# A change to a kernel

A Trainium2 kernel in raw Bass. Each change is traced through the code before it is run; then its result is given, and at the end why.

## The inputs

From the reference program:

~~~python
D_MODEL = 1024
BATCH = 1
SEQ = 512
DEPTH = 2
CONV_DIM = 512
CONV_WIDTH = 3
RET_HEADS = 4
RET_HEAD_DIM = 128
RET_DIM = RET_HEADS * RET_HEAD_DIM
GLA_HEADS = 4
GLA_KEY_HEAD_DIM = 64
GLA_VAL_HEAD_DIM = 128
GLA_KEY_DIM = GLA_HEADS * GLA_KEY_HEAD_DIM
GLA_VAL_DIM = GLA_HEADS * GLA_VAL_HEAD_DIM
GLA_GATE_RANK = 16
GLA_GATE_TAU = 16.0
N_BRANCHES = 3
CHUNK = 64
D_FF = (((8 * D_MODEL + 2) // 3 + 255) // 256) * 256
ROPE_BASE = 10000.0
EPS = 1e-6
IN_COLS = 3 * CONV_DIM + 4 * RET_DIM + 2 * GLA_KEY_DIM + 2 * GLA_VAL_DIM + GLA_GATE_RANK + N_BRANCHES * D_MODEL
DEPTH_2 = 1
HEAD_DIM = 64
D_MIX = D_MODEL
N_HEADS_A = (D_MIX // 2) // HEAD_DIM
N_KV_A = 2
N_HEADS_B = (D_MIX // 2) // HEAD_DIM
DILATED_CONFIGS = ((128, 1), (512, 4), (2048, 16))
Q_BLOCK = 128
GRID_W = 64
ROPE_THETA = 10000.0
D_FF_2 = 2816
NEG_INF = -1e30
A_Q = N_HEADS_A * HEAD_DIM
A_KV = N_KV_A * HEAD_DIM
B_QKV = N_HEADS_B * HEAD_DIM
QKV_COLS = A_Q + 2 * A_KV + 3 * B_QKV
def setup_inputs(seed=0):
    out = dict(first_inputs(seed))
    for name, value in second_inputs(seed + 1).items():
        if name != "x":
            out[name + "_2"] = value
    return out
def setup_inputs(seed=0):
    import zlib
    import numpy as np
    out = dict(_drawn_inputs(seed))
    spreads = {}
    factors = {'ffn1_pre_g_2': 7.795,
     'ffn1_post_g_2': 8.0,
     'mix_pre_g_2': 4.294,
     'mix_post_g_2': 21.3,
     'q_norm_g_2': 8.0,
     'k_norm_g_2': 8.0,
     'ffn2_pre_g_2': 36.863,
     'ffn2_post_g_2': 51.389}
    for name, (base, spread) in spreads.items():
        noise = np.random.default_rng([zlib.crc32(name.encode()), seed]).standard_normal(out[name].shape)
        drawn = base * np.exp(spread * noise) if base else spread * noise
        out[name] = __import__('jax').numpy.asarray(drawn.astype(out[name].dtype))
    for name, factor in factors.items():
        out[name] = (out[name] * factor).astype(out[name].dtype)
    return out
~~~

## The kernel

This version passes the check below. Parts that the changes do not touch are left out, as marked.

~~~python
import math
from contextlib import ExitStack
import numpy as np
import concourse.bass as bass
from concourse import mybir
F32 = mybir.dt.float32
F32R = mybir.dt.float32r
I32 = mybir.dt.int32
U32 = mybir.dt.uint32
ACT = mybir.ActivationFunctionType
ALU = mybir.AluOpType
AX = mybir.AxisListType
CONSTS = 16 * 4
EXP_LN = "natural_log_exp_and_others"
P = 128
T = 512
TT = T // P
D = 1024
KD = D // P
LAYERS = 2
EPS = 1e-6
CONV, RET, GKEY, GVAL, RANK = 512, 512, 256, 512, 16
HEADS = 4
DFF = 2816
FT = DFF // P
HD = 64
NEG = -1e30
LEVELS = (1, 128, 64, 32, 16, 8, 4, 2, 256, 512)
MASKED = LEVELS[1:8]
HALF = P // 2
Q_IN = 6
Q_S = 4
TH = T // 2
LAG = 2
# ... lines 35 to 41 stand in the diff
AHEAD = RING - 1
N_HEAD = 40
N_GATE = 12
# ... lines 45 to 61 left out
P_CONV, P_RETGN, P_GLAGN, P_BA, P_WGA = 32, 44, 48, 52, 54
N_PAR = P_WGA + KD * RANK
H_FIRST, H_F1POST, H_MPRE, H_MPOST, H_F2PRE, H_F2POST, H_QN, H_KN = 0, 8, 16, 24, 32, 40, 48, 49
# ... lines 65 to 72 stand in the diff
    def n(self, p):
        return self.quads * 4 + (self.s + p)
    def slot(self, p):
# ... lines 76 to 82 left out
class Outs:
    def __init__(self, quads, s=0):
        self.quads, self.s = quads, s
    def bank(self, e):
        return (self.s + e) % 4
    def uses(self, e):
        return self.quads + (self.s + e) // 4
# ... lines 90 to 92 left out
    def __init__(self, sem, per, credit=0):
        self.sem, self.per, self.credit = sem, per, credit
    def upto(self, inst, n):
        return inst * self.per + (self.credit + n)
class Use:
    def __init__(self, mem, drained, filled, n):
# ... lines 99 to 105 stand in the diff
        if h >= 1:
            layer += [(f"out{3 + h}", 7)]
        if h >= 2:
            layer += [(f"var{2 + h}", 6)]
    layer += [("out7", 7), ("var6", 6), ("var7", 6), ("post0a", 7), ("post0b", 7), ("pre1", 7), ("post1a", 7), ("post1b", 7)]
# ... lines 111 to 115 left out
    for key, b in layer:
        table[key] = (b, used[b])
# ... lines 118 to 120 left out
    for key, b in second:
        table[key] = (b, used[b])
        used[b] += 1
    return table, per
def build(nc, dram):
    ctx = ExitStack()
    with ctx:
        top = [(nc.sbuf_base + 127) // 128 * 128]
        def place(name, shape, dt=F32, offset=None):
            size = 4 * math.prod(shape[1:])
            if offset is None:
                offset = top[0]
                top[0] += (size + 31) // 32 * 32
                assert top[0] <= nc.sbuf_usable_end, name
            return nc.alloc_sbuf_tensor_at(name, shape, dt, offset=offset)
# ... lines 136 to 138 left out
        u_lo = place("u_lo", [P, KD, T], F32R)
        raw = place("raw", [P, RAW, BLK])
        w_hi = place("w_hi", [P, RING, BLK], F32R)
        w_lo = place("w_lo", [P, RING, BLK], F32R)
        sq_consts = place("sq_consts", [P, N_SQ, P])
        gla_masks = place("gla_masks", [P, len(MASKED), HALF])
        ret_cos = place("ret_cos", [P, T])
        ret_sin = place("ret_sin", [P, T])
        r = place("r", [P, T])
        r_tm = place("r_tm", [P, TT])
        acc = place("acc", [P, T])
        par_all = place("par_all", [P, LAYERS, N_PAR])
        par = place("par", [P, N_PAR])
        par2 = place("par2", [P, N_PAR2])
        inv_freq = place("inv_freq", [P, 1])
        wa2_all = place("wa2_all", [2 * RANK, LAYERS, GKEY])
        wa2 = place("wa2", [2 * RANK, GKEY])
        v_sum = place("v_sum", [P, TT, HEADS])
# ... lines 157 to 163 stand in the diff
        KB = 1024
        place("arena", [P, 88 * KB // 4])
        def region(name, shape, kb, dt=F32):
            assert kb * KB + 4 * math.prod(shape[1:]) <= 88 * KB, name
            return place(name, shape, dt, arena + int(kb * KB))
        sq_x = region("sq_x", [P, KD, T], 0)
        mix_out = region("mix_out", [P, KD, T], 0)
        ffn_out = place("ffn_out", [P, KD, T], F32, u_hi_at)
# ... lines 172 to 174 left out
        s_diag = region("s_diag", [P, HEADS, T], 16)
        s_off = region("s_off", [P, HEADS, 768], 24)
        g_v = region("g_v", [P, TT, GVAL], 36)
        ga_t = region("ga_t", [2 * RANK, T], 44)
        hn_r = region("hn_r", [P, 2, T], 44)
        g_cum = region("g_cum", [P, 2, T], 48)
# ... lines 181 to 188 stand in the diff
        c_b = region("c_b", [P, T], 79)
        z_b = region("z_b", [P, 2, T], 81)
        rot_in = region("rot_in", [P, 2, T], 48)
        rot_s = region("rot_s", [P, 2, T], 52)
        y_b = region("y_b", [P, HEADS, T], 48)
        y_c = region("y_c", [P, HEADS, T], 56)
        r_q = region("r_q", [P, HEADS, T], 64)
        r_k = region("r_k", [P, HEADS, T], 72)
        r_v = region("r_v", [P, TT, RET], 80)
        ret_mask = region("ret_mask", [P, HEADS, T], 36)
# ... lines 199 to 239 left out
        ps = [ctx.enter_context(nc.psum_tensor(f"bank{b}", [P, T], F32)) for b in range(8)]
# ... lines 241 to 259 left out
        drained = [sem(f"drained{b}") for b in range(8)]
        filled = [sem(f"filled{b}") for b in range(8)]
        def ev(name, per, credit=0):
            return Event(sem(name), per, credit)
# ... lines 264 to 268 left out
        r_done = ev("r_done", 3)
        out_sq = ev("out_sq", KD + 1)
        t_done = ev("t_done", 2 * (KD - 1))
        half_done = ev("half_done", 1)
# ... lines 273 to 289 stand in the diff
        y_hi = ev("y_hi", 12)
        y_lo = ev("y_lo", 12)
# ... lines 292 to 322 left out
        def side(key, li=None):
            b, n = side_table[key]
            return Use(ps[b], drained[b], filled[b], n if li is None else li * side_per[b] + n)
# ... lines 326 to 340 left out
        def pe_block(pe, bl, p, ou, e, in_hi, in_lo, k0=0, kn=KD, first=True, last=True, each_k=None):
# ... lines 342 to 345 left out
            for k in range(kn):
# ... lines 347 to 349 left out
                mm = three(ps[b][:, :], w_hi[:, s, w], w_lo[:, s, w], in_hi[:, k0 + k, :], in_lo[:, k0 + k, :],
# ... lines 351 to 379 left out
        def pe_sums_pre(pe, key, s, li=None):
# ... lines 381 to 384 left out
        def pe_sums_half(pe, key, s, hf, paired, li=None):
# ... lines 386 to 421 left out
        def pe_down_end(pe, bl, p, ou, e, key, s, li=None):
# ... lines 423 to 443 left out
        def pe_project_end(pe, bl, p, ou, e, in_hi, in_lo, key, s, li=None):
# ... lines 445 to 461 left out
        def pe_sums_tm(pe, key, li=None):
# ... lines 463 to 490 left out
        def act_rsqrt(act, key, li=None, half=False):
# ... lines 492 to 498 left out
        def act_rsqrt_half(act, key, hf, li=None, half=False):
# ... lines 500 to 543 left out
        def act_rsqrt_tm(act, key, li=None):
# ... lines 545 to 639 left out
        def pe_ffn(pe, s, f, bl, ou, pre, post, li=None, more=True):
# ... lines 641 to 664 left out
        def act_ffn(act, s, f, bl, ou, pre, post, li=None, half=False, next_gains=None):
# ... lines 666 to 690 left out
        def dve_ffn(dve, s, f, bl, ou, post_gains, next_gains=None):
            def up(j):
                b, o = turn(bl, ou, j, N_UP, N_UP)
                for i in range(2):
                    if not isinstance(j, int) or i > 0:
                        dve_split(dve, b, 2 * i + AHEAD)
                    else:
                        dve_split(dve, b, 1 + AHEAD)
                        dve.wait_ge(r_done.sem, r_done.upto(s, 1))
# ... lines 700 to 708 left out
                    dve.wait_ge(drained[o.bank(2 * i + 1)], o.uses(2 * i + 1) + 2)
# ... lines 710 to 717 left out
            for m in range(KD - 1):
                for q in range(3):
                    dve_split(dve, b1, 3 * m + q + AHEAD)
# ... lines 721 to 735 stand in the diff
            return slice(HD * (h % 2), HD * (h % 2) + HD)
        def tok(i, n=1):
            return slice(i * P, (i + n) * P)
# ... lines 739 to 746 left out
        def dilated_part(j):
            h, pair = j % 2, slice(j // 2 % 2 * 2, j // 2 % 2 * 2 + 2)
            of, lo, st = (d_q, d_q_lo, d_q_st) if j < 4 else (d_k, d_k_lo[h], d_k_st)
            rows = head_rows(h)
            return of[rows, pair, :], lo[rows, pair, :], st[h][rows, pair, :]
# ... lines 752 to 756 left out
        def _(sp):
# ... lines 758 to 760 left out
            def load(bl, p, col, size):
                if isinstance(col, int):
                    src = dram["weights"][:, col:col + size]
                else:
                    src = dram["weights"][:, bass.ds(sp.snap(col), size)]
# ... lines 766 to 778 left out
            with sp.Fori(0, LAYERS) as li:
                bl, col = Blocks(li * (N_LAYER // 4)), li * COLS_LAYER
                for i in range(N_HEAD):
                    load(bl, i, col + i * BLK, BLK)
                    if i == RV + 3:
                        src = side("out3", li)
                        sp.wait_ge(src.drained, src.n + 2)
                        sp.dma_start(ret_mask[:, :, :], dram["ret_mask"]).then_inc(masks_in, 16)
                with sp.Fori(0, GATE_TURNS) as j:
                    at = N_HEAD * BLK
                    for i in range(N_GATE):
                        size = BLK if i % 2 == 0 else BLK // 2
# ... lines 791 to 800 left out
            for i in range(N_QKV + KD):
# ... lines 802 to 805 left out
                if 12 <= i < 17:
# ... lines 807 to 809 left out
                    for h in range(2):
                        rows, other = head_rows(h), head_rows(1 - h)
                        sp.dma_start(st[h][other].bitcast(F32), (lo[h][rows] if j < 4 else st[h][rows]).bitcast(F32)).then_inc(dense_stacked, 16)
                if i == N_QKV + AHEAD + RAW - 1:
# ... lines 814 to 816 left out
                    for h in range(2):
                        rows, other = head_rows(h), head_rows(1 - h)
                        sp.dma_start(d_q_st[h][other].bitcast(F32), d_q_lo[rows, :, :].bitcast(F32)).then_inc(dilated_stacked, 16)
                        sp.dma_start(d_k_st[h][other].bitcast(F32), d_k_st[h][rows].bitcast(F32)).then_inc(dilated_stacked, 16)
            ffn(bl.on(N_QKV + KD), col + (N_QKV + KD) * BLK)
            for i in range(2 * KD):
                k, cols = K_ORDER[i % KD], token_half(i // KD)
                sp.wait_ge(x_ready.sem, x_ready.upto(7, i + 1))
                sp.dma_start(dram["out"][:, k, cols], x[:, k, cols]).then_inc(stored, 16)
            sp.wait_ge(stored, 16 * 2 * KD)
        @block.gpsimd
        def _(pool):
            credits = [(lo_split, RAW), (block_done, RING)] + [(d, 1) for d in drained]
            for i, (free, n) in enumerate(credits):
                nc.gpsimd.memset(wait_cell[:, i:i + 1], 0.0).then_inc(free, n)
            nc.gpsimd.memset(warm_r[:, :].bitcast(F32), 0.0).then_inc(warm_set, 1)
            for i in range(X_PARTS):
                pool.wait_ge(x_in[i], 16)
                c = len(credits) + i
                last = KD if i == X_PARTS - 1 else 0
# ... lines 837 to 851 stand in the diff
                    pool.wait_ge(rot_c.sem, rot_c.upto(li, i + 1))
                    nc.gpsimd.tensor_tensor(to, to, rot_s[:, i % 2, :], ALU.add).then_inc(rot_y.sem, 1)
# ... lines 854 to 856 left out
            for i in range(13):
                to, e, tab = rope_tile(i)
                if i < 5:
                    pool.wait_ge(q_n.sem, q_n.upto(0, i + 1))
                else:
                    pool.wait_ge(drained[ou.bank(e)], ou.uses(e) + 2)
                nc.gpsimd.tensor_tensor(to, q_in[:, i % Q_IN, :], rope_tab[:, tab, :], ALU.mult).then_inc(rope_c.sem, 1)
                pool.wait_ge(rope_z.sem, rope_z.upto(0, i + 1))
                pool.wait_ge(rope_c.sem, rope_c.upto(0, i + 1))
                nc.gpsimd.tensor_tensor(to, to, q_s[:, i % Q_S, :], ALU.add).then_inc(rope_y.sem, 1)
            pool.wait_ge(dense_stacked, 160)
            pool.wait_ge(rope_y.sem, 13)
            for h in range(2):
                nc.gpsimd.memset(d_k_lo[h][head_rows(1 - h), :, :].bitcast(F32), 0.0).then_inc(dilated_cleared, 1)
            for j in range(8):
                of, lo, st = dilated_part(j)
                pool.wait_ge(qk_hi.sem, 10 + j + 1)
# ... lines 874 to 909 stand in the diff
                def add(kt, qt, n, s, first=False, last=False):
                    return nc.tensor.matmul(use.mem[:, tok(qt, n)], g_v[:, kt, tok(h)], s, start=first, stop=last)
                for i in range(TT):
                    add(i, i, 1, s_diag[:, h, tok(i)], i == 0)
                add(0, 1, 1, s_off[:, h, 0:128])
                add(2, 3, 1, s_off[:, h, 128:256])
                add(0, 2, 2, s_off[:, h, 256:512])
                add(1, 2, 2, s_off[:, h, 512:768], last=True).then_inc(use.filled, 1)
            def ret_scores(h, li):
# ... lines 919 to 921 left out
                nc.tensor.matmul(use.mem[:, :], r_k[:, h, tok(0)], r_q[:, h, :], start=True, stop=True).then_inc(use.filled, 1)
                use = side(f"s{h}1", li)
                pe.wait_ge(use.drained, use.n + 1)
                nc.tensor.matmul(use.mem[:, 0:384], r_k[:, h, tok(1)], r_q[:, h, tok(1, 3)], start=True, stop=True)
                nc.tensor.matmul(use.mem[:, 384:512], r_k[:, h, tok(3)], r_q[:, h, tok(3)], start=True, stop=True).then_inc(use.filled, 1)
                use = side(f"s{h}2", li)
                pe.wait_ge(use.drained, use.n + 1)
                nc.tensor.matmul(use.mem[:, 0:256], r_k[:, h, tok(2)], r_q[:, h, tok(2, 2)], start=True, stop=True).then_inc(use.filled, 1)
            def ret_out(h, li):
                for i in range(3):
                    src = side(f"s{h}{i}", li)
# ... lines 933 to 938 left out
                for kt, a, b in ((0, 0, 512), (1, 512, 896), (2, 896, 1152), (3, 1152, 1280)):
                    mm = nc.tensor.matmul(use.mem[:, tok(kt, TT - kt)], r_v[:, kt, tok(h)], s[:, a:b], start=kt == 0, stop=kt == 3)
# ... lines 941 to 946 left out
            def layer(li):
# ... lines 948 to 959 left out
                for k in range(KD):
                    nc.tensor.matmul(use.mem[:, :], ga_w[:, k, :], u_hi[:, k, :], start=k == 0, stop=False)
                    mm = nc.tensor.matmul(use.mem[:, :], ga_w[:, k, :], u_lo[:, k, :], start=False, stop=k == KD - 1)
                mm.then_inc(use.filled, 1)
                pe_values(pe, bl, GV, ou, GV)
                src = side("ga", li)
                pe.wait_ge(src.drained, src.n + 2)
                pe.wait_ge(par_done.sem, par_done.upto(li, 2))
                for t in range(2):
# ... lines 969 to 983 stand in the diff
                        gla_out(i - 1, li)
                    if 2 <= i <= 5:
                        head_var(i - 2, li)
                pe_values(pe, bl, RV, ou, RV)
                for h in range(HEADS):
# ... lines 989 to 1082 left out
            def weigh(u):
# ... lines 1084 to 1089 left out
                src = side(f"pt{u}")
# ... lines 1091 to 1094 left out
                for j in range(TT):
                    mm = nc.tensor.matmul(use.mem[:, 0:HD], prob_t[:, u % 2, tok(j)], v[:, j, c:c + HD], start=j == 0, stop=j == TT - 1)
# ... lines 1097 to 1105 left out
            for k in range(KD):
                e = N_QKV + 64 + k
                if k == 0:
                    src = side("o62")
                    pe.wait_ge(src.drained, src.n + 2)
                    src = side("o63")
                    pe.wait_ge(src.drained, src.n + 2)
                pe.wait_ge(drained[ou.bank(e)], ou.uses(e) + 1)
                for t in range(TT):
                    mm = nc.tensor.transpose(ps[ou.bank(e)][:, tok(t)], heads[:, t, tok(k)], ident_c)
# ... lines 1116 to 1125 left out
        def _(act):
            def head_copy(n, li):
# ... lines 1128 to 1132 left out
                nc.scalar.activation(y, use.mem[:, :], ACT.Copy).then_inc(use.drained, 1)
                src = side(f"out{n}", li)
                act.wait_ge(src.drained, src.n + 2)
                nc.scalar.activation(sq_h[n % 2][:, :], y, ACT.Square).then_inc(hn_sq.sem, 1)
            def head_rsqrt(n, li):
                use = side(f"var{n}", li)
                act.wait_ge(use.filled, use.n + 1)
                if n >= 2:
                    act.wait_ge(hn_y.sem, hn_y.upto(li, n - 1))
                nc.scalar.activation(hn_r[:, n % 2, :], use.mem[:, :], ACT.Ln, scale=1.0 / P, bias=EPS).then_inc(use.drained, 1)
# ... lines 1143 to 1158 stand in the diff
                    act.wait_ge(block_done, bl.n(p + 3) + (RING + 1))
                    nc.scalar.activation(to[:, t, :], use.mem[:, :], ACT.Copy, scale=r_tm[:, t:t + 1]).then_inc(use.drained, 1)
            def gate_silu(g, ou, li):
                act.wait_ge(drained[ou.bank(GR + g)], ou.uses(GR + g) + 2)
                nc.scalar.activation(tgate[g % 2][:, :], tgate[g % 2][:, :], ACT.Silu).then_inc(silu_g.sem, 1)
            def y_high(n, li):
                if n < 4:
                    act.wait_ge(conv_y.sem, conv_y.upto(li, n + 1))
                    to, of = ya_hi, c_a[:, :]
                else:
                    act.wait_ge(y_gated.sem, y_gated.upto(li, n - 3))
                    to, of = (yc_hi, y_c[:, n % 4, :]) if n < 8 else (yb_hi, y_b[:, n % 4, :])
                nc.scalar.activation(to[:, n % 4, :], of, ACT.Copy).then_inc(y_hi.sem, 1)
            def rotate(i, ou, li):
                act.wait_ge(drained[ou.bank(RQ + i)], ou.uses(RQ + i) + 2)
                if i >= 2:
                    act.wait_ge(rot_y.sem, rot_y.upto(li, i - 1))
                for to, of in ((0, HALF), (HALF, 0)):
                    act.dma_start(rot_s[to:to + HALF, i % 2, :], rot_in[of:of + HALF, i % 2, :]).then_inc(rot_moved[i % 2], 16)
            def layer(li):
# ... lines 1179 to 1183 left out
                act.wait_ge(zeroed.sem, zeroed.upto(li, 4))
                nc.scalar.activation(ga_w[:, :, 0:RANK], par[:, P_WGA:].rearrange("p (k n) -> p k n", k=KD),
                                     ACT.Copy).then_inc(ga_split.sem, 1)
# ... lines 1187 to 1192 stand in the diff
                values(bl, GV, ou, GV, g_v)
                for t in range(2):
                    act.wait_ge(z_abs.sem, z_abs.upto(li, t + 1))
                    nc.scalar.activation(z_a[t][:, :], z_a[t][:, :], ACT.Exp).then_inc(z_exp.sem, 1)
# ... lines 1197 to 1214 stand in the diff
                    if i <= 4:
                        head_copy(i - 1, li)
# ... lines 1217 to 1223 left out
                for h in range(HEADS):
# ... lines 1225 to 1303 left out
            for i in range(18):
# ... lines 1305 to 1321 left out
                if 2 <= i < 15:
# ... lines 1323 to 1330 left out
                    for q in range(4):
                        to, of = 32 * q, 32 * (q ^ 1)
                        act.dma_start(q_s[to:to + 32, j % Q_S, :], q_in[of:of + 32, j % Q_IN, :]).then_inc(rope_moved[j % Q_S], 16)
                if 6 <= i < 11:
                    of, _, st = dense_tile(i - 6)
                    act.wait_ge(rope_y.sem, i - 5)
                    for h in range(2):
                        rows = head_rows(h)
                        nc.scalar.activation(st[h][rows], of[rows], ACT.Copy).then_inc(qk_hi.sem, 1)
            values(bl, 14, ou, 14, d_v)
            for u in range(65):
                if 2 <= u < 18 and u % 2 == 0:
                    of, _, st = dilated_part(u // 2 - 1)
# ... lines 1344 to 1347 left out
                if u < 64:
                    e = N_QKV + u
                    act.wait_ge(maxed.sem, maxed.upto(0, u + 1))
                    if u >= 3:
                        old = side(f"pt{u - 3}")
                        act.wait_ge(old.filled, old.n + 1)
# ... lines 1354 to 1356 left out
                    nc.scalar.activation(prob[:, u % 3, :], ps[b][:, :], ACT.Exp, bias=row_max[:, u % 4:u % 4 + 1],
                                         accum_out=row_sum[:, u % 4:u % 4 + 1]).then_inc(drained[b], 1)
                if u >= 33:
# ... lines 1360 to 1362 left out
                    old = side(f"o{v - 2}")
                    act.wait_ge(old.filled, old.n + 1)
                    nc.scalar.activation(prob_t[:, v % 2, :], use.mem[:, :], ACT.Copy).then_inc(use.drained, 1)
            for k in range(KD):
                act.wait_ge(turned.sem, turned.upto(0, k + 1))
                nc.scalar.activation(u_hi[:, k, :], ps[ou.bank(N_QKV + 64 + k)][:, :], ACT.Copy).then_inc(hd_hi.sem, 1)
            for m in range(KD - 2):
                act_split(act, bl, N_QKV + m + AHEAD)
                act_out(act, 5, m, bl, N_QKV + m, ou, N_QKV + 64 + KD + m)
            act_join_mix(act, 5, bl, N_QKV, ou, N_QKV + 64 + KD, "post3", None, par2[:, H_F2PRE:H_F2PRE + KD])
# ... lines 1373 to 1421 stand in the diff
                nc.vector.tensor_tensor(lo[:, n % 4, :], of, hi[:, n % 4, :].bitcast(F32), ALU.subtract).then_inc(y_lo.sem, 1)
            def conv(i, bl, ou, li):
                c, part = i // 3, i % 3
# ... lines 1425 to 1451 stand in the diff
            def head_norm(n, li):
                y = (y_c if n < 4 else y_b)[:, n % 4, :]
                gain = (P_GLAGN if n < 4 else P_RETGN) + n % 4
                dve.wait_ge(hn_rr.sem, hn_rr.upto(li, n + 1))
                nc.vector.scalar_tensor_tensor(y, y, par[:, gain:gain + 1], hn_r[:, n % 2, :], ALU.mult, ALU.mult).then_inc(hn_y.sem, 1)
# ... lines 1457 to 1467 left out
            def ret_decay(h, li):
                s, mask = s_ret[:, h % 2, :], ret_mask[:, h, :]
                if h == 0:
                    dve.wait_ge(masks_in, li * 16 + 16)
                if h >= 2:
                    old = side(f"out{2 + h}", li)
# ... lines 1474 to 1484 left out
            def layer(li):
# ... lines 1486 to 1494 left out
                for i in range(4):
                    if i > 1:
                        split(i)
                    if i == 0:
                        split(1)
                        dve.wait_ge(r_done.sem, r_done.upto(s, 1))
                    use = result(ou, i)
                    dve.wait_ge(block_done, bl.n(i) + (RING + 1))
                    if i < 2:
                        nc.vector.scalar_tensor_tensor(g_q[:, i, :], use.mem[:, :], HD ** -0.5, r[:, :], ALU.mult, ALU.mult).then_inc(use.drained, 1)
                    else:
                        nc.vector.tensor_tensor(g_k[:, i - 2, :], use.mem[:, :], r[:, :], ALU.mult).then_inc(use.drained, 1)
# ... lines 1507 to 1512 left out
                for t in range(2):
                    use = side(f"z{t}", li)
                    dve.wait_ge(use.filled, use.n + 1)
                    nc.vector.tensor_scalar(z_b[:, t, :], use.mem[:, :], par[:, P_BA + t:P_BA + t + 1], None, ALU.add).then_inc(use.drained, 1)
                for t in range(2):
                    src = side(f"z{t}", li)
# ... lines 1519 to 1525 stand in the diff
                for t in range(2):
# ... lines 1527 to 1544 stand in the diff
                        y_low(3, li)
                    if i >= 2:
# ... lines 1547 to 1562 left out
                for t in range(TT):
                    dve.wait_ge(drained[ou.bank(RV + t)], ou.uses(RV + t) + 2)
                    nc.vector.tensor_reduce(v_sum[:, t, :], r_v[:, t, :].rearrange("p (h n) -> p h n", h=HEADS),
                                            AX.X, ALU.add).then_inc(rv_sum.sem, 1)
# ... lines 1567 to 1767 left out
    for li in range(LAYERS):
# ... lines 1769 to 1796 left out
    for li in range(LAYERS):
        cols = [per_partition(a["norm_mix_pre"][li + 1] if li + 1 < LAYERS else a["ffn1_pre_g_2"][0])]
# ... lines 1799 to 1802 left out
        out.append(np.concatenate(cols, axis=1))
    return np.stack(out, axis=1)
def second_gains(a):
    cols = [per_partition(a["norm_mix_pre"][0])]
    cols += [per_partition(a[n + "_2"][0]) for n in ("ffn1_post_g", "mix_pre_g", "mix_post_g", "ffn2_pre_g", "ffn2_post_g")]
    cols += [np.concatenate([a[n + "_2"][0][AXIAL]] * 2).reshape(P, 1) for n in ("q_norm_g", "k_norm_g")]
    return np.concatenate(cols, axis=1)
# ... lines 1810 to 1814 left out
    for lev in MASKED:
        mask = (i // lev == j // lev) & (j % lev < lev // 2)
# ... lines 1817 to 1838 left out
def kernel(**inputs):
# ... lines 1840 to 1853 left out
    dram = {k: nc.dram_tensor(f"in_{k}", v.shape, mybir.dt.from_np(v.dtype), kind="ExternalInput").ap() for k, v in arrays.items()}
    dram["out"] = nc.dram_tensor("out", (P, KD, T), F32, kind="ExternalOutput").ap()
# ... lines 1856 to 1859 left out
~~~

## The check

Each version is built for the chip and then run in the instruction-level simulator with its race detector on. The run must end, and the outputs must be finite and agree with the reference within bounds. A version can fail by a data race, a semaphore race, a deadlock, NaN or inf, wrong values, a read of memory that it has not written, or a refusal by the build. The simulator fills memory that was never written with NaN and refuses most reads of bytes that still belong to an earlier tile. The race detector takes semaphore waits and drains, with what follows from them, as order. Queue order serves between TensorE's matmuls and transposes, except in the row-tile case below; on another engine it does not order a compute instruction's write after an earlier compute instruction's read, whatever the distance. It also counts as data races, when nothing orders them, two engines on one PSUM bank and 32-partition quadrant, reads included; two matmuls from different row tiles of one tiling mode into one bank and quadrant; and two Pool instructions in which different Q7 cores both read or both write the same 16 partitions, the cores being counted from each operand's start partition. A wait on an engine's compute instruction covers its earlier compute instructions. Most reads of SBUF or PSUM bytes last written under another tensor's name are refused, padding included.

## Change 1, to the kernel above

~~~diff
--- before.py
+++ after.py
@@ -35,7 +35,7 @@
 K_ORDER = (6, 7, 0, 1, 2, 3, 4, 5)
 LATE_BANK = 5
 X_PARTS = 4
-UNITS = [(lev, t) for lev in LEVELS for t in range(2)]
+LAST = len(LEVELS) - 1
 BLK = 1024
 RING = 4
 RAW = 2
@@ -65,8 +65,8 @@
 N_PAR2 = 50
 C_ONES, C_IDENT, C_BD64 = range(3)
 N_SQ = 3
-def level_keys(u):
-    return [f"gla{u}{i}" for i in range(2 if UNITS[u][0] in (1, 512) else 1)]
+def level_keys(n):
+    return [f"gla{n}{i}" for i in range(HEADS if n in (0, LAST) else 2)]
 class Blocks:
     def __init__(self, quads, s=0):
         self.quads, self.s = quads, s
@@ -99,7 +99,7 @@
         self.mem, self.drained, self.filled, self.n = mem, drained, filled, n
 def side_banks():
     layer = [("pre0", 7), ("tm0", 6), ("ga", 4), ("z0", 5), ("z1", 6)]
-    layer += [(key, 4 + i % 4) for i, key in enumerate(k for u in range(len(UNITS)) for k in level_keys(u))]
+    layer += [(key, 4 + i % 4) for i, key in enumerate(k for n in range(len(LEVELS)) for k in level_keys(n))]
     layer += [("out0", 7), ("out1", 7), ("out2", 7), ("var0", 6), ("out3", 7), ("var1", 6), ("var2", 6), ("var3", 6)]
     for h in range(HEADS):
         layer += [(f"s{h}0", 4), (f"s{h}1", 5), (f"s{h}2", 6)]
@@ -157,7 +157,7 @@
         row_max = place("row_max", [P, 4])
         row_sum = place("row_sum", [P, 4])
         row_inv = place("row_inv", [P, 4])
-        wait_cell = place("wait_cell", [P, 2 * len(UNITS)])
+        wait_cell = place("wait_cell", [P, 40])
         scratch_at = top[0]
         S = [place(f"scratch{i}", [P, T]) for i in range(5)]
         arena = top[0]
@@ -181,8 +181,9 @@
         g_q = region("g_q", [P, 2, T], 52)
         g_k = region("g_k", [P, 2, T], 56)
         lev_e = region("lev_e", [P, 2, T], 60)
-        lev_q = region("lev_q", [P, 2, T], 64)
-        lev_k = region("lev_k", [P, 2, T], 68)
+        lev_q = [region("lev_q0", [P, 2, T], 64), region("lev_q1", [P, 2, T], 44)]
+        lev_k = [region("lev_k0", [P, 2, T], 68), region("lev_k1", [P, 2, T], 81)]
+        r_r = region("r_r", [P, T], 86)
         c_t = region("c_t", [P, T], 72)
         c_z = region("c_z", [P, T + 2], 74)
         c_a = region("c_a", [P, T], 77)
@@ -273,17 +274,17 @@
         late_out = ev("late_out", 1)
         r_tm_done = ev("r_tm_done", 1)
         par_done = ev("par_done", 2)
-        zeroed = ev("zeroed", 4)
+        zeroed = ev("zeroed", 5)
         ga_split = ev("ga_split", 2)
         z_abs = ev("z_abs", 2)
         z_exp = ev("z_exp", 2)
         z_ln = ev("z_ln", 2)
         z_log = ev("z_log", 2)
         cum_done = ev("cum_done", 2)
-        n_lev = len(UNITS) - 2
-        lev_d = ev("lev_d", n_lev)
-        lev_x = ev("lev_x", n_lev)
-        lev_qk = ev("lev_qk", n_lev)
+        lev_d = ev("lev_d", LAST)
+        lev_x = ev("lev_x", LAST)
+        lev_qk = ev("lev_qk", LAST)
+        r_squared = ev("r_squared", 1)
         conv_t = ev("conv_t", 4)
         conv_a = ev("conv_a", 12)
         conv_y = ev("conv_y", 4)
@@ -721,15 +722,16 @@
                 dve_out(dve, s, m, o1, m, post_gains, ffn_out)
             dve_join_ffn(dve, s, f, b1, o1, post_gains, ffn_out, next_gains)
         GQ, GK, GV, CV, RQ, RK, RV, GR, RG = 0, 2, 4, 8, 20, 24, 28, 32, 36
-        unit_no = {u: i for i, u in enumerate(UNITS)}
-        def conv_units(i):
-            return [2 + 2 * (i - 3), 3 + 2 * (i - 3)] if 3 <= i <= 11 else []
+        def both(ap):
+            return ap[:, :, :].rearrange("p t n -> p (t n)")
+        def conv_level(i):
+            return i - 2 if 3 <= i <= 11 else 0
         def halves(ap, lev):
             v = ap.rearrange("p (n b) -> p n b", b=lev)
             return v[:, :, 0:lev // 2], v[:, :, lev // 2:lev]
         def middles(ap, lev):
             v, h = ap.rearrange("p (n b) -> p n b", b=lev), lev // 2
-            return v[:, :, h - 1:h].to_broadcast([P, T // lev, h])
+            return v[:, :, h - 1:h].to_broadcast([P, 2 * T // lev, h])
         def by_head(ap):
             return ap[:, 0:T].rearrange("p (h n) -> p h n", h=2)
         def head_rows(h):
@@ -837,15 +839,16 @@
                 nc.gpsimd.memset(wait_cell[:, c:c + 1], 0.0).then_inc(x_ready.sem, KD // X_PARTS + last)
             with pool.Fori(0, LAYERS) as li:
                 nc.gpsimd.memset(ga_w[:, :, :].bitcast(F32), 0.0).then_inc(zeroed.sem, 1)
-                nc.gpsimd.memset(lev_q[:, :, :], 0.0).then_inc(zeroed.sem, 1)
-                nc.gpsimd.memset(lev_k[:, :, :], 0.0).then_inc(zeroed.sem, 1)
+                nc.gpsimd.memset(lev_q[0][:, :, :], 0.0).then_inc(zeroed.sem, 1)
+                nc.gpsimd.memset(lev_k[0][:, :, :], 0.0).then_inc(zeroed.sem, 1)
                 nc.gpsimd.memset(c_z[:, 0:2], 0.0).then_inc(zeroed.sem, 1)
                 ou = layer_outs(li)
                 for i in range(8):
                     to = (r_q if i < 4 else r_k)[:, i % 4, :]
                     if i == 0:
-                        old = side(f"gla{len(UNITS) - 1}1", li)
-                        pool.wait_ge(old.filled, old.n + 1)
+                        for h in (2, 3):
+                            old = side(f"gla{LAST}{h}", li)
+                            pool.wait_ge(old.filled, old.n + 1)
                     pool.wait_ge(drained[ou.bank(RQ + i)], ou.uses(RQ + i) + 2)
                     nc.gpsimd.tensor_tensor(to, rot_in[:, i % 2, :], ret_cos[:, :], ALU.mult).then_inc(rot_c.sem, 1)
                     pool.wait_ge(rot_z.sem, rot_z.upto(li, i + 1))
@@ -874,36 +877,46 @@
                 nc.gpsimd.tensor_tensor(lo, of, st.bitcast(F32), ALU.subtract).then_inc(dilated_lo.sem, 1)
         @block.tensor
         def _(pe):
-            def unit(u, li):
-                lev, t = UNITS[u]
-                if lev == 1:
+            def level(n, li):
+                if n == 0:
                     for e in range(4):
                         pe.wait_ge(drained[layer_outs(li).bank(GQ + e)], layer_outs(li).uses(GQ + e) + 2)
-                    q, k = g_q[:, t, :], g_k[:, t, :]
                 else:
-                    pe.wait_ge(lev_qk.sem, lev_qk.upto(li, u - 1))
-                    q, k = lev_q[:, u % 2, :], lev_k[:, u % 2, :]
-                for i, key in enumerate(level_keys(u)):
-                    use = side(key, li)
-                    pe.wait_ge(use.drained, use.n + 1)
-                    if lev == 1:
+                    pe.wait_ge(lev_qk.sem, lev_qk.upto(li, n))
+                q, k = lev_q[(n - 1) % 2], lev_k[(n - 1) % 2]
+                use = [side(key, li) for key in level_keys(n)]
+                if n == LAST:
+                    for t in range(2):
+                        for h in range(2):
+                            pe.wait_ge(use[2 * t + h].drained, use[2 * t + h].n + 1)
+                        for kt in range(2):
+                            for h in range(2):
+                                mm = nc.tensor.matmul(use[2 * t + h].mem[:, kt * TH:kt * TH + TH], k[head_rows(h), t, tok(kt)],
+                                                      q[head_rows(h), t, 0:TH], start=True, stop=True)
+                                if kt == 1:
+                                    mm.then_inc(use[2 * t + h].filled, 1)
+                    return
+                for i, bank in enumerate(use):
+                    pe.wait_ge(bank.drained, bank.n + 1)
+                    if n == 0:
+                        t, rows = i // 2, head_rows(i)
                         for kt in range(TT):
-                            mm = nc.tensor.matmul(use.mem[:, tok(kt)], k[head_rows(i), tok(kt)], q[head_rows(i), tok(kt)],
+                            mm = nc.tensor.matmul(bank.mem[:, tok(kt)], g_k[rows, t, tok(kt)], g_q[rows, t, tok(kt)],
                                                   start=True, stop=True)
                     else:
-                        tiles = [i] if lev == 512 else [0, 2] if lev == 256 else range(TT)
-                        n = T // 2 // len(tiles)
+                        tiles = [0, 2] if LEVELS[n] == 256 else range(TT)
+                        size = T // 2 // len(tiles)
                         for c, kt in enumerate(tiles):
-                            cols = slice(c * n, (c + 1) * n)
-                            mm = nc.tensor.matmul(by_head(use.mem)[:, :, cols], k[:, tok(kt)], by_head(q)[:, :, cols],
+                            cols = slice(c * size, (c + 1) * size)
+                            mm = nc.tensor.matmul(by_head(bank.mem)[:, :, cols], k[:, i, tok(kt)], by_head(q[:, i, :])[:, :, cols],
                                                   start=True, stop=True)
-                    mm.then_inc(use.filled, 1)
+                    mm.then_inc(bank.filled, 1)
             def gla_out(h, li):
                 if h % 2 == 0:
                     for t in range(TT):
                         pe.wait_ge(drained[layer_outs(li).bank(GV + t)], layer_outs(li).uses(GV + t) + 2)
                     for hh in range(2):
-                        src = side(f"gla{unit_no[(512, h // 2)]}{hh}", li)
+                        src = side(f"gla{LAST}{h + hh}", li)
                         pe.wait_ge(src.drained, src.n + 2)
                 use = side(f"out{h}", li)
                 pe.wait_ge(use.drained, use.n + 1)
@@ -969,15 +982,13 @@
                     use = side(f"z{t}", li)
                     pe.wait_ge(use.drained, use.n + 1)
                     nc.tensor.matmul(use.mem[:, :], wa2[:, tok(t)], ga_t[:, :], start=True, stop=True).then_inc(use.filled, 1)
-                unit(0, li)
-                unit(1, li)
+                level(0, li)
                 for i in range(12):
                     project(CV + i)
-                    for u in conv_units(i - 1):
-                        unit(u, li)
+                    if conv_level(i - 1):
+                        level(conv_level(i - 1), li)
                 project(RQ)
-                for u in conv_units(11):
-                    unit(u, li)
+                level(LAST, li)
                 for i in range(1, 8):
                     project(RQ + i)
                     if i <= 4:
@@ -1143,16 +1154,23 @@
                 src = side(f"var{n}", li)
                 act.wait_ge(src.drained, src.n + 2)
                 nc.scalar.activation(hn_r[:, n % 2, :], hn_r[:, n % 2, :], ACT.Exp, scale=-0.5).then_inc(hn_rr.sem, 1)
-            def level_exp(u, li):
-                act.wait_ge(lev_d.sem, lev_d.upto(li, u - 1))
-                nc.scalar.activation(lev_e[:, u % 2, :], lev_e[:, u % 2, :], ACT.Exp, scale=1.0 / 16).then_inc(lev_x.sem, 1)
-            def take_off(u, li):
-                lev, t = UNITS[u]
-                for i, key in enumerate(level_keys(u)):
+            def level_exp(n, li):
+                act.wait_ge(lev_d.sem, lev_d.upto(li, n))
+                nc.scalar.activation(both(lev_e), both(lev_e), ACT.Exp, scale=1.0 / 16).then_inc(lev_x.sem, 1)
+            def take_off(n, li):
+                for i, key in enumerate(level_keys(n)):
                     use = side(key, li)
                     act.wait_ge(use.filled, use.n + 1)
-                    a = 0 if lev == 256 else 256 * (i + 1)
-                    nc.scalar.activation(s_off[:, 2 * t:2 * t + 2, a:a + T // 2], by_head(use.mem), ACT.Copy).then_inc(use.drained, 1)
+                    if n == LAST:
+                        nc.scalar.activation(s_off[:, i, TH:3 * TH], use.mem[:, :], ACT.Copy).then_inc(use.drained, 1)
+                    else:
+                        nc.scalar.activation(s_off[:, 2 * i:2 * i + 2, 0:TH], by_head(use.mem), ACT.Copy).then_inc(use.drained, 1)
+            def first_tap(i, ou, li):
+                c = i // 3
+                act.wait_ge(drained[ou.bank(CV + i)], ou.uses(CV + i) + 2)
+                if c > 0:
+                    act.wait_ge(y_lo.sem, y_lo.upto(li, c))
+                nc.scalar.activation(c_a[:, :], c_z[:, 0:T], ACT.Copy, scale=par[:, P_CONV + c:P_CONV + c + 1]).then_inc(conv_a.sem, 1)
             def values(bl, p, ou, e, to):
                 for t in range(TT):
                     use = result(ou, e + t)
@@ -1187,6 +1205,8 @@
                 split(1)
                 act_rsqrt(act, "pre0", li)
                 act_rsqrt_tm(act, "tm0", li)
+                act.wait_ge(r_done.sem, r_done.upto(s, 1))
+                nc.scalar.activation(r_r[:, :], r[:, :], ACT.Square).then_inc(r_squared.sem, 1)
                 for i in range(2, 8):
                     split(i)
                 act.wait_ge(r_tm_done.sem, r_tm_done.upto(li, 1))
@@ -1197,18 +1217,19 @@
                 for t in range(2):
                     act.wait_ge(z_exp.sem, z_exp.upto(li, t + 1))
                     nc.scalar.activation(z_a[t][:, :], z_a[t][:, :], ACT.Ln, bias=1.0).then_inc(z_ln.sem, 1)
+                nc.scalar.activation(both(lev_q[1]), both(lev_q[0]), ACT.Copy).then_inc(zeroed.sem, 1)
                 for i in range(12):
                     split(CV + i)
-                    for u in conv_units(i):
-                        level_exp(u, li)
+                    if i % 3 == 1:
+                        first_tap(i, ou, li)
+                    if conv_level(i + 1):
+                        level_exp(conv_level(i + 1), li)
                     if i == 11:
-                        take_off(16, li)
-                        take_off(17, li)
+                        take_off(LAST - 1, li)
                     if i % 3 == 2:
                         y_high(i // 3, li)
                 split(RQ)
-                take_off(18, li)
-                take_off(19, li)
+                take_off(LAST, li)
                 for i in range(1, 8):
                     split(RQ + i)
                     rotate(i - 1, ou, li)
@@ -1373,49 +1394,51 @@
             act_ffn(act, 6, 3, bl.on(N_QKV + KD), ou.on(N_QKV + 64 + 2 * KD), "pre4", "post4", half=True)
         @block.vector
         def _(dve):
-            def exponents(u, li):
-                lev, t = UNITS[u]
-                cl, cr = halves(g_cum[:, t, :], lev)
-                mid = middles(g_cum[:, t, :], lev)
-                el, er = halves(lev_e[:, u % 2, :], lev)
-                if t == 0:
+            def exponents(n, li):
+                lev = LEVELS[n]
+                cl, cr = halves(both(g_cum), lev)
+                mid = middles(both(g_cum), lev)
+                el, er = halves(both(lev_e), lev)
+                if n == 1:
                     dve.wait_ge(cum_done.sem, cum_done.upto(li, 2))
-                if u >= 4:
-                    dve.wait_ge(lev_qk.sem, lev_qk.upto(li, u - 3))
+                else:
+                    dve.wait_ge(lev_qk.sem, lev_qk.upto(li, n - 1))
                 nc.vector.tensor_tensor(er, cr, mid, ALU.subtract)
                 nc.vector.tensor_tensor(el, mid, cl, ALU.subtract).then_inc(lev_d.sem, 1)
-            def decayed(u, li):
-                lev, t = UNITS[u]
-                el, er = halves(lev_e[:, u % 2, :], lev)
-                dve.wait_ge(lev_x.sem, lev_x.upto(li, u - 1))
-                if u >= 4:
-                    for key in level_keys(u - 2):
+            def decayed(n, li):
+                lev, q, k = LEVELS[n], lev_q[(n - 1) % 2], lev_k[(n - 1) % 2]
+                dve.wait_ge(lev_x.sem, lev_x.upto(li, n))
+                if n > 2:
+                    for key in level_keys(n - 2):
                         old = side(key, li)
                         dve.wait_ge(old.filled, old.n + 1)
-                for h in range(2):
-                    to = by_head(lev_q[:, u % 2, :])[head_rows(h), h, :].rearrange("p (n b) -> p n b", b=lev // 2)
-                    nc.vector.tensor_tensor(to, halves(g_q[:, t, :], lev)[1][head_rows(h)], er[head_rows(h)], ALU.mult)
-                nc.vector.tensor_tensor(halves(lev_k[:, u % 2, :], lev)[0], halves(g_k[:, t, :], lev)[0], el, ALU.mult).then_inc(lev_qk.sem, 1)
-            def select(u, li):
-                lev, t = UNITS[u]
-                if lev == 1:
-                    for h, key in enumerate(level_keys(u)):
-                        use = side(key, li)
-                        dve.wait_ge(use.filled, use.n + 1)
-                        tiles = [ap.rearrange("p (a n) -> p a n", a=TT) for ap in (s_diag[:, 2 * t + h, :], use.mem[:, :])]
+                def right(ap):
+                    return ap.rearrange("p t (n b) -> p t n b", b=lev)[:, :, :, lev // 2:]
+                if n == LAST:
+                    nc.vector.tensor_tensor(q[:, :, 0:TH], g_q[:, :, TH:T], lev_e[:, :, TH:T], ALU.mult)
+                else:
+                    for h in range(2):
+                        rows = head_rows(h)
+                        to = q[rows, :, h * TH:h * TH + TH].rearrange("p t (n b) -> p t n b", b=lev // 2)
+                        nc.vector.tensor_tensor(to, right(g_q[rows, :, :]), right(lev_e[rows, :, :]), ALU.mult)
+                nc.vector.tensor_tensor(halves(both(k), lev)[0], halves(both(g_k), lev)[0],
+                                        halves(both(lev_e), lev)[0], ALU.mult).then_inc(lev_qk.sem, 1)
+            def select(n, li):
+                lev = LEVELS[n]
+                for i, key in enumerate(level_keys(n)):
+                    use = side(key, li)
+                    dve.wait_ge(use.filled, use.n + 1)
+                    if n == 0:
+                        tiles = [ap.rearrange("p (a n) -> p a n", a=TT) for ap in (s_diag[:, i, :], use.mem[:, :])]
                         diagonal = ident_c.rearrange("p (o n) -> p o n", o=1).to_broadcast([P, TT, P])
                         nc.vector.tensor_tensor(tiles[0], tiles[1], diagonal, ALU.mult).then_inc(use.drained, 1)
-                elif lev in MASKED:
-                    use = side(f"gla{u}0", li)
-                    dve.wait_ge(use.filled, use.n + 1)
-                    n, b = P // lev, lev // 2
-                    mask = gla_masks[:, MASKED.index(lev), :].rearrange("p (o n b) -> p o n b", o=1, b=b).to_broadcast([P, TT, n, b])
-                    nc.vector.memset(wait_cell[:, u:u + 1], 0.0)
-                    for h in range(2):
-                        to = s_diag[:, 2 * t + h, :].rearrange("p (a n b) -> p a n b", a=TT, b=lev)[:, :, :, b:]
-                        of = by_head(use.mem)[:, h, :].rearrange("p (a n b) -> p a n b", a=TT, b=b)
-                        copy = nc.vector.copy_predicated(to, mask.bitcast(U32), of)
-                    copy.then_inc(use.drained, 1)
+                    else:
+                        b = lev // 2
+                        mask = gla_masks[:, MASKED.index(lev), :].rearrange("p (o n b) -> p o n b", o=1, b=b).to_broadcast([P, 2 * TT, P // lev, b])
+                        nc.vector.memset(wait_cell[:, 2 * n + i:2 * n + i + 1], 0.0)
+                        to = s_diag[:, 2 * i:2 * i + 2, :].rearrange("p h (a n b) -> p (h a) n b", a=TT, b=lev)[:, :, :, b:]
+                        of = use.mem[:, :].rearrange("p (a n b) -> p a n b", a=2 * TT, b=b)
+                        nc.vector.copy_predicated(to, mask.bitcast(U32), of).then_inc(use.drained, 1)
             def y_low(n, li):
                 dve.wait_ge(y_hi.sem, y_hi.upto(li, n + 1))
                 hi, lo, of = ((ya_hi, ya_lo, c_a[:, :]), (yc_hi, yc_lo, y_c[:, n % 4, :]), (yb_hi, yb_lo, y_b[:, n % 4, :]))[n // 4]
@@ -1425,27 +1448,25 @@
                 use = result(ou, CV + i)
                 dve.wait_ge(block_done, bl.n(CV + i) + (RING + 1))
                 if part == 0:
-                    nc.vector.tensor_tensor(c_t[:, :], use.mem[:, :], r[:, :], ALU.mult).then_inc(use.drained, 1)
-                    dve.wait_ge(drained[ou.bank(CV + i)], ou.uses(CV + i) + 2)
-                    nc.vector.tensor_tensor(c_t[:, :], c_t[:, :], r[:, :], ALU.mult).then_inc(conv_t.sem, 1)
+                    if c == 0:
+                        dve.wait_ge(r_squared.sem, r_squared.upto(li, 1))
+                    nc.vector.tensor_tensor(c_t[:, :], use.mem[:, :], r_r[:, :], ALU.mult).then_inc(use.drained, 1)
                 elif part == 1:
-                    dve.wait_ge(conv_t.sem, conv_t.upto(li, c + 1))
-                    nc.vector.tensor_tensor(c_z[:, 2:], use.mem[:, :], c_t[:, :], ALU.mult).then_inc(use.drained, 1)
-                    dve.wait_ge(drained[ou.bank(CV + i)], ou.uses(CV + i) + 2)
+                    dve.wait_ge(drained[ou.bank(CV + i - 1)], ou.uses(CV + i - 1) + 2)
                     if c == 0:
                         dve.wait_ge(zeroed.sem, zeroed.upto(li, 4))
-                    for w in range(3):
-                        gain = par[:, P_CONV + 4 * w + c:P_CONV + 4 * w + c + 1]
-                        if w == 0:
-                            nc.vector.tensor_scalar(c_a[:, :], c_z[:, 0:T], gain, None, ALU.mult).then_inc(conv_a.sem, 1)
-                        else:
-                            dve.wait_ge(conv_a.sem, conv_a.upto(li, 3 * c + w))
-                            nc.vector.scalar_tensor_tensor(c_a[:, :], c_z[:, w:w + T], gain, c_a[:, :], ALU.mult, ALU.add).then_inc(conv_a.sem, 1)
+                    nc.vector.tensor_tensor(c_z[:, 2:], use.mem[:, :], c_t[:, :], ALU.mult).then_inc(use.drained, 1)
                 else:
                     nc.vector.tensor_tensor(c_b[:, :], use.mem[:, :], r[:, :], ALU.mult).then_inc(use.drained, 1)
                     dve.wait_ge(drained[ou.bank(CV + i)], ou.uses(CV + i) + 2)
                     dve.wait_ge(conv_a.sem, conv_a.upto(li, 3 * c + 3))
                     nc.vector.tensor_tensor(c_a[:, :], c_a[:, :], c_b[:, :], ALU.mult).then_inc(conv_y.sem, 1)
+            def next_taps(i, li):
+                c = i // 3
+                for w in (1, 2):
+                    gain = par[:, P_CONV + 4 * w + c:P_CONV + 4 * w + c + 1]
+                    dve.wait_ge(conv_a.sem, conv_a.upto(li, 3 * c + w))
+                    nc.vector.scalar_tensor_tensor(c_a[:, :], c_z[:, w:w + T], gain, c_a[:, :], ALU.mult, ALU.add).then_inc(conv_a.sem, 1)
             def rotated(i, li):
                 dve.wait_ge(rot_moved[i % 2], li * 128 + (i // 2 * 32 + 32))
                 nc.vector.tensor_tensor(rot_s[:, i % 2, :], rot_s[:, i % 2, :], ret_sin[:, :], ALU.mult).then_inc(rot_z.sem, 1)
@@ -1519,7 +1540,6 @@
                     dve.wait_ge(src.drained, src.n + 2)
                     nc.vector.scalar_tensor_tensor(z_a[t][:, :], z_b[:, t, :], -1.0, z_b[:, t, :], ALU.mult, ALU.min).then_inc(z_abs.sem, 1)
                 select(0, li)
-                select(1, li)
                 for t in range(2):
                     dve.wait_ge(z_ln.sem, z_ln.upto(li, t + 1))
                     nc.vector.scalar_tensor_tensor(z_b[:, t, :], z_b[:, t, :], 0.0, z_a[t][:, :], ALU.min, ALU.subtract).then_inc(z_log.sem, 1)
@@ -1527,18 +1547,20 @@
                     dve.wait_ge(z_log.sem, z_log.upto(li, t + 1))
                     nc.vector.tensor_tensor_scan(g_cum[:, t, :], ones_c[:, 0:1].to_broadcast([P, T]), z_b[:, t, :], 0.0,
                                                  ALU.mult, ALU.add).then_inc(cum_done.sem, 1)
-                dve.wait_ge(zeroed.sem, zeroed.upto(li, 4))
+                dve.wait_ge(zeroed.sem, zeroed.upto(li, 5))
                 for i in range(12):
-                    for u in conv_units(i):
-                        exponents(u, li)
                     split(CV + i)
                     if i % 3 == 0 and i > 0:
                         y_low(i // 3 - 1, li)
                     conv(i, bl, ou, li)
-                    for u in conv_units(i):
-                        decayed(u, li)
-                    for u in conv_units(i - 1):
-                        select(u, li)
+                    if conv_level(i):
+                        decayed(conv_level(i), li)
+                    if i % 3 == 1:
+                        next_taps(i, li)
+                    if conv_level(i + 1):
+                        exponents(conv_level(i + 1), li)
+                    if 0 < conv_level(i - 1) < LAST - 1:
+                        select(conv_level(i - 1), li)
                 for i in range(8):
                     split(RQ + i)
                     if i == 0:
~~~

### Trace

1. The diff, hunk by hunk.
   - `UNITS` goes and `LAST` = 9. `level_keys(n)` gives 4 keys for n = 0 and n = 9, else 2. The side bank table follows.
   - `wait_cell` becomes 40 columns.
   - Arena: `lev_q`/`lev_k` become pairs at 64/44 KB and 68/81 KB, and `r_r` sits at 86 KB.
   - Events: `zeroed` 5 per layer, `lev_*` 9 per layer, new `r_squared`.
   - Helpers `both`, `conv_level`, `middles`.
   - Pool: memsets on `lev_q[0]` and `lev_k[0]`, and the `r_q` wait moves to two keys.
   - PE: `level`, the `gla_out` keys and the calls.
   - ACT: `level_exp`, `take_off`, `first_tap`, the `r_r` square, the copy into `lev_q[1]`.
   - DVE: `exponents`, `decayed`, `select`, `conv`, `next_taps` and loop order.

2. Bank table. The old keys were 4 + 16 + 4 = 24, and the new ones are 4 + 8·2 + 4 = 24. Both go round banks 4 to 7, so later uses keep their counts. Level 0 has banks 4, 5, 6, 7. Level 9 has positions 20 to 23, again 4, 5, 6, 7.

3. Could row tiles meet in one bank? Level 0 gives bank i only rows `head_rows(i)`. Level 9 alternates h = 0 and 1, but writes `use[2 * t + h]`, one row half per bank. Before either, `drained` of the bank is awaited, which follows the earlier fill. No bank takes both row tiles within a use.

4. Arena sizes. `lev_q1` is 44 to 48, `lev_k1` 81 to 85, `r_r` 86 to 88 KB, which exactly meets the 88 KB bound. `c_b` ends at 81. The overlaps of `lev_q1`, `lev_k1` and `r_r` with the other printed regions are `ga_t` and `hn_r` with `lev_q1`, `z_b` with `lev_k1`, and `r_v` (80 to 88) with `lev_k1` and `r_r`.

5. Does the ACT copy into `lev_q[1]` destroy `ga_t` too early? ACT has waited `z_exp` 2, hence `z_abs` 2, which follows DVE's wait on the filled z1 bank. The matmuls reading `ga_t` are complete. The source `lev_q[0]` is zeroed: the earlier ACT wait on `zeroed` 4 covers it. `hn_r` is written after `take_off` has seen the levels filled.

6. `r_r`: ACT waits `r_done` and squares. DVE waits `r_squared` at c = 0. Its last read is at i = 9. ACT's `y_high(3)` waits `conv_y` 4, which is later on DVE, before ACT can write `r_v` there. Ordered.

7. Convolution. At i = 0 `c_t` is written with the `drained` increment. At i = 1 DVE waits `drained[ou.bank(CV + i - 1)]` for it, and `zeroed` 4, then writes `c_z`. ACT's `first_tap` waits for `drained` of CV+1, then writes `c_a`, making `conv_a` 1. `next_taps` waits 1, then 2, and conv(2) waits 3. At i = 4 the `c_z` write follows that wait of 3, so ACT's and DVE's reads are over. `first_tap` for c = 1 waits `y_lo` 1, emitted by DVE at i = 3. No cycle: DVE's conv(1) needs projection 1, for which ACT has already split ahead.

8. Level pipeline. DVE runs `exponents(1)` at i = 2, ACT `level_exp(1)` at i = 2, DVE `decayed(1)` at i = 3, PE `level(1)` after project CV+4, and `select(1)` at i = 4 after conv(4). Middle trip i = 7: `decayed(5)`, `exponents(6)` waiting `lev_qk` 5, `select(4)`. Last: `decayed(9)` at i = 11, `level(9)` after project RQ, `take_off(8)` at ACT's i = 11, `take_off(9)` after split RQ. `decayed` for n > 2 waits for the fills of n-2 before overwriting the same pair slot. Counts and direction agree.

9. Shapes for the last two levels. n = 8, lev 256: tiles 0 and 2, size 128, go to `s_off` columns 0:256. n = 9: `kt * TH` gives 256 per key tile, 512 in all, copied to `s_off` columns 256:768, as `gla_out` reads. Operands for lev 512 lie in `q[..., 0:TH]`, written for all rows.

10. `wait_cell`: DVE columns `2 * n + i` run 2 to 15, the same set as the old u. In `select`, the merge `(h a)` has a uniform step of 128, giving 8 tiles, which matches the mask broadcast.

11. Who fills each byte of the pair buffers before its first read? For `lev_q[0]` and `lev_k[0]`, Pool's memsets over both t planes. For `lev_q[1]`, ACT's `activation(both(lev_q[1]), both(lev_q[0]), ACT.Copy)`. For `lev_k[1]`, the five `zeroed` increments are ga_w, lev_q[0], lev_k[0], c_z and the ACT copy. None touches it. The name is new, so no unchanged omitted line can write it.

12. Do the level writes cover it? Slot 1 is first used at n = 2, lev = 64. `decayed(2)` writes `halves(both(k), lev)[0]`: columns 0 to 31, 64 to 95, and so on. Columns 32 to 63, 96 to 127 and the like keep what was there: `z_b`, region 81, the same 4 KB, written by DVE in `scalar_tensor_tensor(z_b[:, t, :], ...)`.

13. Does `level(2)` read them? `tiles = range(TT)`, and the stationary operand is `k[:, i, tok(kt)]`, all 128 columns of each tile. At kt = 0 it takes columns 32 to 63, last written under the name `z_b`. The resulting score rows would be dropped by the mask, and the values are finite, so numbers alone would survive. The check nevertheless refuses this read of bytes last written under another tensor's name. This read happens in layer 0 on every schedule.

14. Could the overwrite of `z_b` itself race? The scans signal `cum_done`, and `exponents(1)` waits 2 before any `decayed`. Ordered. `r_v` lands at 80 KB only after ACT saw level 8 filled.

15. Weighing. Waits, banks and shapes traced above hold. The certain fault is the missing initialisation of the right halves of `lev_k[1]`, met at the first matmul of level 2. No earlier failure appears in the printed lines. The forecast is a refused read of another tensor's bytes.

Verdict before the run: it reads memory that it has not written, or goes out of bounds (chance of passing: 5 in 100).

### Result

The version read memory that it had not written, or went out of bounds.

~~~text
RuntimeError: Attempt to read data for sbuf tensor lev_k1_97 (id: 54) accessed memory that's potentially conflicting with
  - z_b_103 (line 135, 
~~~

## Trying a fix

Steps 11 to 13 found it: `lev_k1_97` is `lev_k[1]`, and the conflicting `z_b_103` is `z_b`, both at 81 KB; the message is cut after line 135. The buffer needs clearing after both scans have read `z_b` and before `decayed(2)`.

~~~diff
--- before.py
+++ after.py
@@ -275,5 +275,5 @@
         r_tm_done = ev("r_tm_done", 1)
         par_done = ev("par_done", 2)
-        zeroed = ev("zeroed", 5)
+        zeroed = ev("zeroed", 6)
         ga_split = ev("ga_split", 2)
         z_abs = ev("z_abs", 2)
@@ -843,4 +843,6 @@
                 nc.gpsimd.memset(lev_k[0][:, :, :], 0.0).then_inc(zeroed.sem, 1)
                 nc.gpsimd.memset(c_z[:, 0:2], 0.0).then_inc(zeroed.sem, 1)
+                pool.wait_ge(cum_done.sem, cum_done.upto(li, 2))
+                nc.gpsimd.memset(lev_k[1][:, :, :], 0.0).then_inc(zeroed.sem, 1)
                 ou = layer_outs(li)
                 for i in range(8):
@@ -1548,5 +1550,5 @@
                     nc.vector.tensor_tensor_scan(g_cum[:, t, :], ones_c[:, 0:1].to_broadcast([P, T]), z_b[:, t, :], 0.0,
                                                  ALU.mult, ALU.add).then_inc(cum_done.sem, 1)
-                dve.wait_ge(zeroed.sem, zeroed.upto(li, 5))
+                dve.wait_ge(zeroed.sem, zeroed.upto(li, 6))
                 for i in range(12):
                     split(CV + i)
~~~

Each layer, Pool fills both planes of `lev_k[1]` after `cum_done` 2, and DVE waits for all six `zeroed` increments before its loop. The scans need only Pool's earlier clears, so no cycle appears. Waits for 4 remain valid, since Pool's extra increment follows its first four. No space is added. The remaining risk is a second fault hidden by this early refusal, perhaps among the new overlaps or in left-out code. Chance of passing: 84 in 100.

The patched version passed the check.

The run confirms that clearing `lev_k[1]` after `cum_done` 2 cures the refused read, and shows no second fault; the patched version was not run on a chip. The change's paired slots stay. The `zeroed` 6 wait stands before DVE's loop, so it also holds back DVE's loop work before `decayed(2)`, though DVE first writes slot 1 there, at i = 4; on the printed code (not run), a wait for 6 in `decayed(2)` would order enough.

## Why change 1 failed

The deciding rule is the stated check: most reads of bytes last written under another tensor's name are refused, this matmul's among them, whether or not the values matter. In the kernel before the change, Pool's memset of the whole `lev_k` protected this read.

Only the checker objects, on the printed code (not run): a stale column of k reaches only its own output partition. Levels 2, 4 and 6 go through `copy_predicated`, whose mask keeps `j % lev < lev // 2`; this takes `j` as the key's partition, since the lines that set `i` and `j` are left out. Level 8 reads tiles 0 and 2, which `decayed(8)` writes fully. On that reading the added clear meets the check's rule and changes no output.

The trace in hindsight. The forecast was right. Steps 11 to 13 decided it: the list of `zeroed` increments, the column count at lev 64, and the full-width stationary read. Step 7's claim that ACT has split ahead, and step 14's order for the `r_v` writes, lean partly on left-out lines. The result bears out step 13's claim that masked, finite leftovers are refused. The patched version's pass agrees with steps 3 and 6 to 10 in the simulator, and with step 5, since the early copy into `lev_q[1]` stays where it was.

To carry over. When one zeroed buffer is split into two alternating ones, list for each new name the write that fills every byte its reader takes, above all where the level writes cover only half the columns and the matmul loads whole tiles.
